# A change to a kernel

A Trainium2 kernel in raw Bass. Each change is traced through the code before it is run; then its result is given, and at the end why.

## The inputs

From the reference program:

~~~python
D_MODEL = 1024
BATCH = 1
SEQ = 256
DEPTH = 1
DEC_BATCH = 1
DEC_SEQ = 64
PAST_LEN = 512
CHUNK = 64
RET_HEADS = 4
RET_DK = 128
RET_DV = 256
RET_QK = RET_HEADS * RET_DK
RET_V = RET_HEADS * RET_DV
CONV_DIM = D_MODEL
CONV_WIDTH = 31
CONV_HIST = CONV_WIDTH - 1
N_GROUPS = 4
EXPERTS_PER_GROUP = 8
TOP_K_INNER = 2
EXPERT_FF = 512
PLE_DIM = 256
LN_EPS = 1e-5
ROPE_BASE = 10000.0
DN_ALPHA = float((2 * DEPTH) ** 0.25)
DN_BETA = float((8 * DEPTH) ** -0.25)
SPLITS = [RET_QK, 2 * RET_QK, 2 * RET_QK + RET_V, 2 * RET_QK + 2 * RET_V,
          2 * RET_QK + 2 * RET_V + 2 * CONV_DIM, 2 * RET_QK + 2 * RET_V + 2 * CONV_DIM + D_MODEL]
IN_COLS = 2 * RET_QK + 2 * RET_V + 2 * CONV_DIM + 2 * D_MODEL
kernel_name = 'retention_conformer_hmoe_stream_step'
~~~

The reference program's inputs, by name, type and shape:

~~~text
x_prompt: float32 [1, 256, 1024]
x_sample: float32 [1, 64, 1024]
p_prompt: float32 [1, 1, 256, 256]
p_sample: float32 [1, 1, 64, 256]
state_ret: float32 [1, 1, 4, 128, 256]
state_conv: float32 [1, 1, 30, 1024]
ln_in_g: float32 [1024]
ln_in_b: float32 [1024]
w_in: float32 [1, 1024, 7168]
w_ret_out: float32 [1, 1024, 1024]
conv_w: float32 [1, 31, 1024]
conv_b: float32 [1, 1024]
conv_ln_g: float32 [1, 1024]
conv_ln_b: float32 [1, 1024]
w_conv_out: float32 [1, 1024, 1024]
w_out: float32 [1, 1024, 1024]
ln1_g: float32 [1, 1024]
ln1_b: float32 [1, 1024]
w_route_g: float32 [1, 1024, 4]
b_route_g: float32 [1, 4]
w_route_e: float32 [1, 4, 1024, 8]
b_route_e: float32 [1, 4, 8]
w_exp_gate: float32 [1, 4, 8, 1024, 512]
w_exp_up: float32 [1, 4, 8, 1024, 512]
w_exp_down: float32 [1, 4, 8, 512, 1024]
w_ple_proj: float32 [1, 256, 1024]
w_ple_gate: float32 [1, 1024, 1024]
ln2_g: float32 [1, 1024]
ln2_b: float32 [1, 1024]
~~~

## The kernel

This version passes the check below. Parts that the changes do not touch are left out, as marked.

~~~python
import math
import numpy as np
import concourse.bass as bass
from concourse import mybir
D_MODEL, SEQ, DEC_SEQ, PAST_LEN, CHUNK = 1024, 256, 64, 512, 64
TOK = SEQ + DEC_SEQ
TILES = 3
ROWS = [128, 128, 64]
KT = D_MODEL // 128
HEADS, DK, DV = 4, 128, 256
CONV_W = 31
HIST = CONV_W - 1
UCOLS = HIST + SEQ + HIST + DEC_SEQ
CCOLS = UCOLS - HIST
S0 = SEQ + HIST
GROUPS, PER_GROUP = 4, 8
EXPERTS = GROUPS * PER_GROUP
FF = 512
PLE = 256
EPS = 1e-5
ALPHA = 2.0 ** 0.25
SLOTS = 64
ROUNDS = -(-TOK // SLOTS)
BIG = 1e30
CH = 2048
GLU0, QKV0, G0, GA0, RET0, GB0, CONV0, OUT0, PROJ0, GATE0, DENSE = 0, 8, 16, 20, 24, 28, 32, 36, 40, 41, 45
PER_ROUND = 6 * EXPERTS
RAW_D, RAW_X = 4, 6
C_ID, C_ONES, C_MASK = 0, 128, 256
C_XI = C_MASK + HEADS * 448
C_ZETA = C_XI + HEADS * 64
C_COS = C_ZETA + 12
C_SIN = C_COS + 192
C_IOTA = C_SIN + 192
C_EOFF = C_IOTA + 64
C_PRIO4 = C_EOFF + EXPERTS
C_PRIO8 = C_PRIO4 + 4
C_N = C_PRIO8 + 8
GAMMA = [1.0 - 2.0 ** (-5.0 - h) for h in range(HEADS)]
# ... lines 40 to 47 left out
        for first, cols in ((0, np.arange(256)), (128, np.arange(128, 256))):
# ... lines 49 to 70 left out
    def __init__(self, nc, start, size):
        self.nc, self.start, self.next, self.end = nc, start, start, start + size
    def put(self, name, shape, dt, width=4):
        size = -(-int(np.prod(shape[1:])) * width // 32) * 32
        assert self.next + size <= self.end, (name, self.next + size - self.end)
        self.next += size
        return self.nc.alloc_sbuf_tensor_at(name, list(shape), dt, offset=self.next - size)
class Chain:
    def __init__(self, engine, sem):
        self.engine, self.sem, self.n = engine, sem, 0
    def __call__(self, instruction):
        self.n += 1
        instruction.then_inc(self.sem, 1)
        self.engine.wait_ge(self.sem, self.n)
def _program(nc, wstream, x, p_t, state_ret, state_conv, consts, triangle, conv_params, route_w, route_b,
             ln_in, ln1, ln2, y, ret_p, ret_s, conv_p, conv_s):
    F, R, B16 = mybir.dt.float32, mybir.dt.float32r, mybir.dt.bfloat16
    U32, I32 = mybir.dt.uint32, mybir.dt.int32
    ALU, ACT, X = mybir.AluOpType, mybir.ActivationFunctionType, mybir.AxisListType.X
    ds = bass.ds
    y_rows = nc.dram_tensor("y_rows", [ROUNDS * EXPERTS * SLOTS, D_MODEL], F, kind="Internal").ap()
# ... lines 92 to 98 left out
    spot["ret"] = o
    def area(name, size=None, skip=0):
        return Area(nc, spot[name] + skip, size if size else sizes[name] - skip)
    a = area("fixed")
# ... lines 103 to 113 left out
    whi = a.put("w_hi", [128, 2, CH], R)
    wlo = a.put("w_lo", [128, 2, CH], R)
# ... lines 116 to 139 left out
    AT = [a.put("AT_hi", [128, KT, TOK], R), a.put("AT_lo", [128, KT, TOK], R)]
    a = area("v")
    CT = [a.put("CT_hi", [128, KT, CCOLS], R), a.put("CT_lo", [128, KT, CCOLS], R)]
# ... lines 143 to 148 left out
    a = area("h")
    h1T = [a.put("h1T_hi", [128, KT, TOK], R), a.put("h1T_lo", [128, KT, TOK], R)]
    raw_x = [Area(nc, s, CH * 4).put(f"raw_x{i}", [128, CH], F) for i, s in enumerate(
        (spot["u"], spot["u"] + CH * 4, spot["v"], spot["v"] + CH * 4, spot["v"] + 2 * CH * 4, spot["g"]))]
    a = Area(nc, spot["u"] + 2 * CH * 4, spot["v"] - spot["u"] - 2 * CH * 4)
    ln_gb = a.put("ln_gb", [128, 2, D_MODEL], F)
    pT_raw = a.put("pT_raw", [128, 2, TOK], F)
    pT = [a.put("pT_hi", [128, 2, TOK], R), a.put("pT_lo", [128, 2, TOK], R)]
    h1T_f = Area(nc, a.next, a.end - a.next).put("h1T_f", [128, KT, TOK], F)
    base_rows = a.put("base_rows", [128, TILES, D_MODEL], F)
    a = area("ga", end - spot["ga"])
    h1b = a.put("h1b", [128, 3, TILES, D_MODEL], B16, 2)
    rankm = a.put("rankm", [128, TILES, EXPERTS + 1], F)
# ... lines 162 to 177 left out
    taken = a.put("taken", [128, TILES, EXPERTS], F)
    taken16 = a.put("taken16", [128, TILES, EXPERTS], B16, 2)
    rank = a.put("rank", [128, TILES + 1, EXPERTS], F)
    wide = a.put("wide_tmp", [128, D_MODEL], F)
    gate_sig = wide[:].rearrange("p (a c) -> p a c", a=2)
    a = area("ring")
    xs = a.put("xs", [128, KT, 2, SLOTS], R)
    gcp = a.put("gate_cp", [64, FF], F)
    gsum = a.put("gate_sum", [64, FF], F)
    gsil = a.put("gate_silu", [64, FF], F)
    ucp = a.put("up_cp", [64, FF], F)
    usum = a.put("up_sum", [64, FF], F)
    act_rows = a.put("act_rows", [128, FF], F)
    aT = a.put("actT", [128, FF // 128, 2, SLOTS], R)
    ycp = a.put("y_cp", [64, D_MODEL], F)
    ysb = a.put("y_sb", [64, D_MODEL], F)
    yg = area("split").put("y_gathered", [128, 2, TILES, D_MODEL], F)
    ps = nc.alloc_psum_tensor("ps", [128, 8, 512], F)
    ident = const[:, C_ID:C_ID + 128]
    meanw = const[:, C_ONES:C_ONES + 128]
    s = {n: nc.alloc_semaphore(n) for n in (
        "x_in const_in ln_in_in conv_in state_in route_in ln1_in ple_in ln2_in "
# ... lines 200 to 209 left out
    raw_d_in = [nc.alloc_semaphore(f"raw_dense_in{i}") for i in range(RAW_D)]
    raw_x_in = [nc.alloc_semaphore(f"raw_expert_in{i}") for i in range(RAW_X)]
    def ss(name):
        return s[name]
    def triple(b):
        return (4, 5, 6) if b % 2 == 0 else (0, 1, 2)
    def chunk_of(r, e, j):
        return DENSE + r * PER_ROUND + (j if isinstance(e, int) and e == 0 else 4 + (e - 1) * 6 + j)
    block = nc.Block()
    block.__enter__()
    @block.sync
    def _(sp):
        for t in range(TILES):
            sp.dma_start(rows[0:ROWS[t], t, :], x[128 * t:128 * t + ROWS[t], :]).then_inc(ss("x_in"), 16)
        sp.dma_start(ln_in_gb[:], ln_in.unsqueeze(0).broadcast_to([128, 2, D_MODEL])).then_inc(ss("ln_in_in"), 16)
        sp.dma_start(const[:], consts).then_inc(ss("const_in"), 16)
        sp.dma_start(triu[:], triangle).then_inc(ss("const_in"), 16)
        for i in range(RAW_D):
            sp.dma_start(raw_d[:, i, :], wstream[i]).then_inc(raw_d_in[i], 16)
        with sp.Fori(1, 11) as n:
            for i in range(RAW_D):
                sp.wait_ge(ss("lo_ready"), n * RAW_D + (i - RAW_D + 1))
                sp.dma_start(raw_d[:, i, :], wstream[ds(n * RAW_D + i, 1)].rearrange("a p c -> (a p) c")).then_inc(raw_d_in[i], 16)
        sp.wait_ge(ss("m_ready"), 4)
        for l in range(4):
            sp.dma_start(raw_x[l][:], wstream[DENSE + l]).then_inc(raw_x_in[l], 16)
        for l in range(4, RAW_X):
            sp.dma_start(raw_x[l][:], wstream[DENSE + l]).then_inc(raw_x_in[l], 16)
        sp.wait_ge(ss("lo_ready"), DENSE - RAW_D)
        sp.dma_start(raw_d[:, 0, :], wstream[DENSE - 1]).then_inc(raw_d_in[0], 16)
        def fetch(r, e, j, l6):
            c = chunk_of(r, e, j)
            sp.wait_ge(ss("lo_ready"), c - RAW_X + 1)
            sp.dma_start(raw_x[l6][:], wstream[ds(chunk_of(0, e, j), 1)].rearrange("a p c -> (a p) c")).then_inc(raw_x_in[l6], 16)
        def fetch_round(r):
            if not (isinstance(r, int) and r == 0):
                for j in range(4):
                    fetch(r, 0, j, j)
                for j in range(2):
                    fetch(r, 1, j, 4 + j)
            for j in range(2, 6):
                fetch(r, 1, j, j - 2)
            with sp.Fori(2, EXPERTS) as e:
                for j in range(6):
                    fetch(r, e, j, (4 + j) % 6)
            for j in range(2):
                fetch(r, EXPERTS, j, (4 + j) % 6)
        fetch_round(0)
        sp.wait_ge(ss("more_ready"), 1)
        flag = sp.value_load(more[0:1, 0:1], min_val=0, max_val=1)
        with sp.If(flag > 0):
            with sp.Fori(1, ROUNDS) as r:
                fetch_round(r)
        for t in range(TILES):
            sp.wait_ge(ss("final_rows"), t + 1)
            sp.dma_start(y[128 * t:128 * t + ROWS[t], :], rows[0:ROWS[t], t, :]).then_inc(ss("y_out"), 16)
        sp.wait_ge(ss("y_out"), 16 * TILES)
    @block.gpsimd
    def _(pool):
# ... lines 269 to 285 left out
        def store_rows(n):
            pool.wait_ge(ss("y_ready"), n + 1)
            pool.dma_start(y_rows[ds(n * SLOTS, SLOTS), :], ysb[:]).then_inc(ss("y_stored"), 16)
            pool.wait_ge(ss("y_stored"), n * 16 + 16)
            pool.sem_inc(ss("y_free"), 1)
        with pool.Fori(0, EXPERTS) as n:
            store_rows(n)
        def gather_rows(count):
            pool.wait_ge(ss("pos_ready"), 1)
            for t in range(TILES):
                for k in range(2):
                    pool.indirect_dma_start(
                        out=yg[0:ROWS[t], k, t, :], out_offset=None, in_=y_rows[0:count, :],
                        in_offset=bass.IndirectOffsetOnAxis(ap=pos_u[0:ROWS[t], k, t:t + 1], axis=0),
                        bounds_check=count - 1).then_inc(ss("y_got"), 16)
# ... lines 301 to 309 left out
    def _(act):
        go = nc.scalar.activation
        def hi(i):
            act.wait_ge(raw_d_in[i % RAW_D], 16 * (i // RAW_D + 1))
            if i >= 2:
                act.wait_ge(ss("pe_done"), i - 1)
            go(whi[:, i % 2, :], raw_d[:, i % RAW_D, :], ACT.Copy).then_inc(ss("hi_ready"), 1)
        roots = [0]
        def root():
            roots[0] += 1
            act.wait_ge(ss("var_in"), roots[0])
            go(rstd[:], mv[:, :, 1], ACT.Sqrt).then_inc(ss("root_out"), 1)
        root()
        for k in range(KT):
            act.wait_ge(ss("hT_psum"), k + 1)
            go(hT[0][:, k, :], ps[:, k % 2, 0:TOK], ACT.Copy).then_inc(ss("hT_hi"), 1)
        def head_copies(h):
            act.wait_ge(ss("heads_T"), h + 1)
            for w in range(2):
                go(qkT[:, h % 2, w, :], ps[:, 2 * (h % 2) + w, 0:TOK], ACT.Copy).then_inc(ss("heads_copied"), 1)
        def state_copy(h):
            act.wait_ge(ss("kv_ready"), h + 1)
            go(ret_out[:, h, :], ps[:, 7, 0:DV], ACT.Copy).then_inc(ss("kv_out"), 1)
        for i in range(DENSE):
            hi(i)
# ... lines 335 to 337 left out
            if i in (14, 16):
                b = (i - 10) // 2
                act.wait_ge(ss("pe_done"), i)
                for t in range(TILES):
                    go(vrow[0:ROWS[t], t, (b - 2) * 512:(b - 1) * 512], ps[0:ROWS[t], triple(b)[t], :], ACT.Copy).then_inc(ss("v_ready"), 1)
            if i == 16:
                head_copies(0)
# ... lines 345 to 349 left out
            if 17 <= i <= 20:
                c = i - 1 - G0
                act.wait_ge(ss("pe_done"), i)
                b = 2 * ((i - 1) % 2)
                go(gT[:, 2 * c:2 * c + 2, :], ps[:, b:b + 2, 0:TOK], ACT.Sigmoid).then_inc(ss("sig_ready"), 1)
            if i == 21:
                for v in range(KT):
                    act.wait_ge(ss("at_ready"), v + 1)
                    go(AT[0][:, v, :], at_tmp[:, v % 2, :], ACT.Copy).then_inc(ss("at_hi"), 1)
            if 21 <= i <= 24 or 29 <= i <= 32:
                c, w = (i - 1 - GA0, 12 + i - 1 - GA0) if i <= 24 else (i - 1 - GB0, 20 + i - 1 - GB0)
                act.wait_ge(ss("pe_done"), i)
                act.wait_ge(ss("wide_free"), 2 + w)
                if i == 21:
                    act.wait_ge(ss("states_out"), 32)
                b = 2 * ((i - 1) % 2)
                go((sA if i <= 24 else sB)[:, 2 * c:2 * c + 2, :], ps[:, b:b + 2, 0:TOK], ACT.Sigmoid).then_inc(ss("wide_free"), 1)
            if i == 30:
                act.wait_ge(ss("centred"), 1)
                act.wait_ge(ss("conv_out1"), 32)
                go(sq[:], cT[:], ACT.Square).then_inc(ss("squared"), 1)
            if i == 31:
# ... lines 372 to 374 left out
                for j in range(KT):
                    go(cT[:, j, :], cT[:, j, :], ACT.Silu, bias=conv_par[:, j, CONV_W + 2:CONV_W + 3],
                       scale=conv_par[:, j, CONV_W + 1:CONV_W + 2]).then_inc(ss("silu_ready"), 1)
                    act.wait_ge(ss("silu_ready"), j + 1)
                    go(CT[0][:, j, :], cT[:, j, :], ACT.Copy).then_inc(ss("ct_hi"), 1)
            if 33 <= i <= 36:
                c = i - 1 - CONV0
                act.wait_ge(ss("m_ready"), c + 1)
                go(mT[0][:, 2 * c:2 * c + 2, :], sA[:, 2 * c:2 * c + 2, :], ACT.Copy).then_inc(ss("m_hi_ready"), 1)
            if i == 40:
                root()
                for k in range(KT):
                    act.wait_ge(ss("h1T_psum"), k + 1)
                    bank = 3 + 4 * (k % 2)
                    go(h1T_f[:, k, :], ps[:, bank, 0:TOK], ACT.Copy).then_inc(ss("h1T_copied"), 1)
                    go(h1T[0][:, k, :], ps[:, bank, 0:TOK], ACT.Copy).then_inc(ss("h1T_hi_s"), 1)
                act.wait_ge(ss("logT_psum"), 1)
                go(logT[:], ps[0:36, 3, 0:TOK], ACT.Identity, bias=b_route[:]).then_inc(ss("logT_ready"), 1)
# ... lines 393 to 396 left out
                act.wait_ge(ss("h1_rows"), TILES)
                go(h1b[:, 0], rows[:], ACT.Copy).then_inc(ss("part_hi"), 1)
                act.wait_ge(ss("part_rest"), 1)
                go(h1b[:, 1], base_rows[:], ACT.Copy).then_inc(ss("part_mid"), 1)
                act.wait_ge(ss("part_rest"), 2)
                go(h1b[:, 2], base_rows[:], ACT.Copy).then_inc(ss("part_last"), 1)
                act.wait_ge(ss("ple_in"), 16)
                go(pT[0][:], pT_raw[:], ACT.Copy).then_inc(ss("pT_hi_s"), 1)
            if i == 41:
                act.wait_ge(ss("pe_done"), 41)
                act.wait_ge(ss("part_rest"), 2)
                for b in range(2):
                    for t in range(TILES):
                        go(base_rows[0:ROWS[t], t, 512 * b:512 * b + 512], ps[0:ROWS[t], triple(b)[t], :], ACT.Copy).then_inc(ss("proj_evac"), 1)
            if i in (43, 44):
                b = i - 43
                act.wait_ge(ss("pe_done"), 43 + 2 * b)
                for t in range(TILES):
                    n = 3 * b + t
                    if n >= 2:
                        act.wait_ge(ss("pe_mul"), n - 1)
                    go(gate_sig[0:ROWS[t], n % 2, :], ps[0:ROWS[t], triple(b)[t], :], ACT.Sigmoid).then_inc(ss("gate_sig_s"), 1)
        act.wait_ge(ss("lo_ready"), DENSE)
        def hi_x(r, e, j, l6, n):
            act.wait_ge(raw_x_in[l6], (n + EXPERTS * r) * 16 + 16)
            c = chunk_of(r, e, j)
            act.wait_ge(ss("pe_done"), c - 1)
            go(whi[:, (DENSE + (j if isinstance(e, int) and e == 0 else j + 4)) % 2, :], raw_x[l6][:], ACT.Copy).then_inc(ss("hi_ready"), 1)
        def x_high(r, e):
            act.wait_ge(ss("x_gathered"), r * (EXPERTS + 1) + e + 1)
            go(xs[:, :, 0, :], ps[:, 0, :].rearrange("p (k s) -> p k s", k=KT), ACT.Copy).then_inc(ss("x_hi"), 1)
        def act_high(n):
            act.wait_ge(ss("act_T"), n + 1)
            go(aT[:, :, 0, :], ps[:, 3, :].rearrange("p (k s) -> p k s", k=4)[:, :, 0:SLOTS], ACT.Copy).then_inc(ss("act_hi"), 1)
        def y_copy(n, done):
            act.wait_ge(ss("pe_done"), done)
            go(ycp[:], ps[64:128, 4:6, :].rearrange("p a c -> p (a c)"), ACT.Copy).then_inc(ss("y_copied"), 1)
        def gate_copy(n, done):
            act.wait_ge(ss("pe_done"), done)
            go(gcp[:], ps[64:128, 1, :], ACT.Copy).then_inc(ss("gate_copied"), 1)
        def up_copy(n, done):
            act.wait_ge(ss("pe_done"), done)
            go(ucp[:], ps[64:128, 2, :], ACT.Copy).then_inc(ss("up_copied"), 1)
        def silu(n):
            act.wait_ge(ss("gate_summed"), n + 1)
            go(gsil[:], gsum[:], ACT.Silu).then_inc(ss("gate_silued"), 1)
        def expert(r, e, first=False, second=False):
            n = r * EXPERTS + e
            c0 = chunk_of(r, e, 0)
            f = [0] * 4 if first else [e - 1, e - 1, e, e, e, e]
            l = [0, 1, 2, 3] if first else [4, 5, 0, 1, 2, 3]
            hi_x(r, e, 0, l[0], f[0])
            hi_x(r, e, 1, l[1], f[1])
            x_high(r, e)
            if not first:
                if not second:
                    y_copy(n - 2, c0)
                act_high(n - 1)
            hi_x(r, e, 2, l[2], f[2])
            gate_copy(n, c0 + 2)
            hi_x(r, e, 3, l[3], f[3])
            if not first:
                hi_x(r, e, 4, l[4], f[4])
            up_copy(n, c0 + 4)
            silu(n)
            if not first:
                hi_x(r, e, 5, l[5], f[5])
        def rounds(r):
            expert(r, 0, first=True)
            expert(r, 1, second=True)
            with act.Fori(2, EXPERTS) as e:
                expert(r, e)
            hi_x(r, EXPERTS, 0, 4, EXPERTS - 1)
            hi_x(r, EXPERTS, 1, 5, EXPERTS - 1)
            c0 = chunk_of(r, EXPERTS, 0)
            y_copy(0, c0)
            act_high(r * EXPERTS + EXPERTS - 1)
            act.wait_ge(ss("y_ready"), r * EXPERTS + EXPERTS - 1)
            y_copy(0, c0 + 2)
        rounds(0)
        act.wait_ge(ss("more_ready"), 1)
        flag = act.value_load(more[0:1, 0:1], min_val=0, max_val=1)
        with act.If(flag > 0):
            with act.Fori(1, ROUNDS) as r:
                rounds(r)
        root()
    @block.vector
    def _(dve):
        V = nc.vector
        tt, stt, ts = V.tensor_tensor, V.scalar_tensor_tensor, V.tensor_scalar
        link = Chain(dve, ss("dve_step"))
        def lo(i):
            dve.wait_ge(ss("hi_ready"), i + 1)
            tt(wlo[:, i % 2, :], raw_d[:, i % RAW_D, :], whi[:, i % 2, :].bitcast(F), ALU.subtract).then_inc(ss("lo_ready"), 1)
        roots = [0]
        def rows_norm(gb, out_sem, out=lambda t: rows[0:ROWS[t], t, :], tmp=ln_tmp):
# ... lines 493 to 506 left out
        def eps_root():
            roots[0] += 1
            ts(mv[:, :, 1], mv[:, :, 1], EPS, None, ALU.add).then_inc(ss("var_in"), 1)
            dve.wait_ge(ss("root_out"), roots[0])
            link(V.reciprocal(rstd[:], rstd[:]))
# ... lines 512 to 518 left out
        for k in range(KT):
            dve.wait_ge(ss("hT_hi"), k + 1)
            tt(hT[1][:, k, :], ps[:, k % 2, 0:TOK], hT[0][:, k, :].bitcast(F), ALU.subtract).then_inc(ss("hT_lo"), 1)
        dve.wait_ge(ss("conv_in"), 32)
        dve.wait_ge(ss("const_in"), 32)
        taps = [(j, k) for j in range(KT) for k in range(CONV_W)]
        def conv(count):
            for j, k in taps[:count]:
                src, w = uT[:, j, k:k + CCOLS], conv_par[:, j, k:k + 1]
                if k == 0:
                    i = ts(cT[:, j, :], src, w, conv_par[:, j, CONV_W:CONV_W + 1], ALU.mult, ALU.add)
                else:
                    i = stt(out=cT[:, j, :], in0=src, scalar=w, in1=cT[:, j, :], op0=ALU.mult, op1=ALU.add)
                i.then_inc(ss("taps_done"), 1)
                dve.wait_ge(ss("taps_done"), j * CONV_W + k + 1)
            del taps[:count]
        def rotary(w, t):
# ... lines 536 to 540 left out
            A = rot[0:q, 0, :].rearrange("p (h a d) -> p h a d", h=HEADS, a=2)
# ... lines 542 to 548 left out
            dve.wait_ge(ss("row_free"), 6 + TILES * w + t + 1)
            tt(out[:, :, 0, :], A[:, :, 0, :], Bv[:, :, 0, :], ALU.subtract).then_inc(ss("qk_rows"), 1)
            tt(out[:, :, 1, :], A[:, :, 1, :], Bv[:, :, 1, :], ALU.add).then_inc(ss("qk_rows"), 1)
            dve.wait_ge(ss("qk_rows"), 2 * (TILES * w + t + 1))
        def head_scores(h):
            dve.wait_ge(ss("heads_T"), h + 1)
            for t in range(TILES):
                kr = qk[0:ROWS[t], 1, t, h * DK:(h + 1) * DK]
                ts(kr, kr, const[0:ROWS[t], C_ZETA + 4 * t + h:C_ZETA + 4 * t + h + 1], None, ALU.mult).then_inc(ss("kz_ready"), 1)
            dve.wait_ge(ss("heads_copied"), 2 * h + 1)
            tt(qx[:, h % 2, :], qkT[:, h % 2, 0, 256:320], const[:, C_XI + 64 * h:C_XI + 64 * h + 64], ALU.mult).then_inc(ss("masked"), 1)
            dve.wait_ge(ss("scores"), h + 1)
            m = C_MASK + 448 * h
            tt(sT[:, h % 2, 0:384], ps[:, 4, 0:384], const[:, m:m + 384], ALU.mult).then_inc(ss("masked"), 1)
            tt(sT[0:64, h % 2, 384:448], ps[0:64, 4, 384:448], const[0:64, m + 384:m + 448], ALU.mult).then_inc(ss("masked"), 1)
# ... lines 564 to 576 left out
        def at_part(v):
            dve.wait_ge(ss("onT_psum"), v + 1)
            tt(at_tmp[:, v % 2, :], ps[:, 5 + v % 2, 0:TOK], gT[:, v, :], ALU.mult).then_inc(ss("at_ready"), 1)
            dve.wait_ge(ss("at_hi"), v + 1)
            tt(AT[1][:, v, :], at_tmp[:, v % 2, :], AT[0][:, v, :].bitcast(F), ALU.subtract).then_inc(ss("at_lo"), 1)
        def bc(ap, shape):
            return ap.broadcast_to(shape)
        def first_max(values, prio, out, width, at_max):
            shape = [128, TILES, width]
            link(stt(out=out, in0=values, scalar=0.0, in1=bc(prio.unsqueeze(1), shape), op0=ALU.is_ge, op1=ALU.mult))
            link(V.tensor_reduce(r1[:, at_max, :], out, X, ALU.max))
            link(tt(out, out, bc(r1[:, at_max, :].unsqueeze(2), shape), ALU.is_equal))
# ... lines 589 to 601 left out
            def by_group(ap):
                return ap.rearrange("p t (g e) -> p t g e", g=GROUPS)
# ... lines 604 to 652 left out
        def gates(b):
            for t in range(TILES):
                n = 3 * b + t
                q = ROWS[t]
                dve.wait_ge(ss("gate_sig_s"), n + 1)
                br = base_rows[0:q, t, 512 * b:512 * b + 512]
                tt(br, br, gate_sig[0:q, n % 2, :], ALU.mult).then_inc(ss("pe_mul"), 1)
        def pick(r, e):
            tt(onehot[:], iota[:].unsqueeze(1).broadcast_to([128, TILES, SLOTS]),
               rankm[:, :, ds(e, 1)].broadcast_to([128, TILES, SLOTS]), ALU.is_equal).then_inc(ss("onehot_ready"), 1)
        for i in range(DENSE):
# ... lines 664 to 673 left out
            if i in (10, 12):
                dve.wait_ge(ss("pe_done"), i)
                for t in range(TILES):
                    rotary((i - 10) // 2, t)
# ... lines 678 to 689 left out
            if 25 <= i <= 28:
                c = i - 1 - RET0
                dve.wait_ge(ss("pe_done"), i)
                dve.wait_ge(ss("wide_free"), 2 + 16 + c)
                tt(sA[:, 2 * c:2 * c + 2, :], ps[:, b:b + 2, 0:TOK], sA[:, 2 * c:2 * c + 2, :], ALU.mult).then_inc(ss("wide_free"), 1)
            if 1 <= i <= 27 and i != 16:
                conv(10)
            if i == 29:
                conv(len(taps))
                dve.wait_ge(ss("mean_ready"), 1)
                tt(cT[:], cT[:], ps[:, 7, 0:CCOLS].unsqueeze(1).broadcast_to([128, KT, CCOLS]), ALU.subtract).then_inc(ss("centred"), 1)
            if i == 30:
                dve.wait_ge(ss("var_ready"), 1)
                dve.wait_ge(ss("states_out"), 32)
                ts(cstat[:], ps[:, 7, 0:CCOLS], EPS, None, ALU.add).then_inc(ss("cstd_ready"), 1)
            if i == 31:
# ... lines 706 to 708 left out
                for j in range(KT):
                    dve.wait_ge(ss("ct_hi"), j + 1)
                    tt(CT[1][:, j, :], cT[:, j, :], CT[0][:, j, :].bitcast(F), ALU.subtract).then_inc(ss("ct_lo"), 1)
            if 33 <= i <= 36:
                c = i - 1 - CONV0
                dve.wait_ge(ss("pe_done"), i)
                dve.wait_ge(ss("wide_free"), 2 + 24 + c)
                g = sB[:, 2 * c:2 * c + 2, :]
# ... lines 717 to 722 left out
                dve.wait_ge(ss("m_hi_ready"), c + 1)
                tt(mT[1][:, 2 * c:2 * c + 2, :], sA[:, 2 * c:2 * c + 2, :], mT[0][:, 2 * c:2 * c + 2, :].bitcast(F), ALU.subtract).then_inc(ss("m_lo_ready"), 1)
            if i in (38, 40):
                blk = (i - 38) // 2
                dve.wait_ge(ss("pe_done"), i)
                for t in range(TILES):
                    rr = rows[0:ROWS[t], t, 512 * blk:512 * blk + 512]
                    stt(out=rr, in0=rr, scalar=ALPHA, in1=ps[0:ROWS[t], triple(blk)[t], :], op0=ALU.mult, op1=ALU.add).then_inc(ss("out_evac"), 1)
            if i == 40:
# ... lines 732 to 734 left out
                for k in range(KT):
                    dve.wait_ge(ss("h1T_hi_s"), k + 1)
                    tt(h1T[1][:, k, :], ps[:, 3 + 4 * (k % 2), 0:TOK], h1T[0][:, k, :].bitcast(F), ALU.subtract).then_inc(ss("h1T_lo_s"), 1)
                route()
            if i in (43, 44):
                gates(i - 43)
        dve.wait_ge(ss("pe_mul"), 6)
        for t in range(TILES):
            q = ROWS[t]
            stt(out=base_rows[0:q, t, :], in0=rows[0:q, t, :], scalar=ALPHA, in1=base_rows[0:q, t, :],
                op0=ALU.mult, op1=ALU.add).then_inc(ss("base_ready"), 1)
        def lo_x(r, e, j, l6):
            c = chunk_of(r, e, j)
            dve.wait_ge(ss("hi_ready"), c + 1)
            k = (DENSE + (j if isinstance(e, int) and e == 0 else j + 4)) % 2
            tt(wlo[:, k, :], raw_x[l6][:], whi[:, k, :].bitcast(F), ALU.subtract).then_inc(ss("lo_ready"), 1)
        def x_low(n):
            dve.wait_ge(ss("x_hi"), n + 1)
            tt(xs[:, :, 1, :], ps[:, 0, :].rearrange("p (k s) -> p k s", k=KT), xs[:, :, 0, :].bitcast(F), ALU.subtract).then_inc(ss("x_lo"), 1)
        def act_low(n):
            dve.wait_ge(ss("act_hi"), n + 1)
            tt(aT[:, :, 1, :], ps[:, 3, :].rearrange("p (k s) -> p k s", k=4)[:, :, 0:SLOTS], aT[:, :, 0, :].bitcast(F), ALU.subtract).then_inc(ss("act_lo"), 1)
        def y_sum(n):
            dve.wait_ge(ss("y_copied"), n + 1)
            dve.wait_ge(ss("y_free"), n + 1)
            tt(ysb[:], ps[0:64, 4:6, :].rearrange("p a c -> p (a c)"), ycp[:], ALU.add).then_inc(ss("y_ready"), 1)
        def expert(r, e, first=False, second=False):
            n = r * EXPERTS + e
            l = [0, 1, 2, 3] if first else [4, 5, 0, 1, 2, 3]
            lo_x(r, e, 0, l[0])
            lo_x(r, e, 1, l[1])
            x_low(n)
            if not first:
                if not second:
                    y_sum(n - 2)
                act_low(n - 1)
            pick(r, e + 1)
            lo_x(r, e, 2, l[2])
            lo_x(r, e, 3, l[3])
            dve.wait_ge(ss("gate_copied"), n + 1)
            tt(gsum[:], ps[0:64, 1, :], gcp[:], ALU.add).then_inc(ss("gate_summed"), 1)
            if not first:
                lo_x(r, e, 4, l[4])
            dve.wait_ge(ss("up_copied"), n + 1)
            tt(usum[:], ps[0:64, 2, :], ucp[:], ALU.add).then_inc(ss("up_summed"), 1)
            dve.wait_ge(ss("gate_silued"), n + 1)
            dve.wait_ge(ss("up_summed"), n + 1)
            tt(act_rows[0:SLOTS, :], gsil[:], usum[:], ALU.mult).then_inc(ss("act_ready"), 1)
            if not first:
                lo_x(r, e, 5, l[5])
        def rounds(r):
            if not isinstance(r, int):
                ts(iota[:], iota[:], float(SLOTS), None, ALU.add).then_inc(ss("slots_moved"), 1)
                dve.wait_ge(ss("slots_moved"), r)
                pick(r, 0)
            expert(r, 0, first=True)
            expert(r, 1, second=True)
            with dve.Fori(2, EXPERTS) as e:
                expert(r, e)
            lo_x(r, EXPERTS, 0, 4)
            lo_x(r, EXPERTS, 1, 5)
            y_sum(r * EXPERTS + EXPERTS - 2)
            act_low(r * EXPERTS + EXPERTS - 1)
            y_sum(r * EXPERTS + EXPERTS - 1)
        link(V.memset(act_rows[SLOTS:128, :], 0.0))
        rounds(0)
        dve.wait_ge(ss("more_ready"), 1)
        flag = dve.value_load(more[0:1, 0:1], min_val=0, max_val=1)
        with dve.If(flag > 0):
            with dve.Fori(1, ROUNDS) as r:
                rounds(r)
# ... lines 806 to 816 left out
    def _(pe):
        mm, tr = nc.tensor.matmul, nc.tensor.transpose
        def three(out, wh, wl, xh, xl, first, last):
            mm(out, wh, xh, start=first, stop=False)
            mm(out, wh, xl, start=False, stop=False)
            return mm(out, wl, xh, start=False, stop=last)
        def wide(c, par, src, cols, credit):
            pe.wait_ge(ss("lo_ready"), c + 1)
            pe.wait_ge(ss("wide_free"), credit)
            w = [q[:, par, :].rearrange("p (k c) -> p k c", k=KT) for q in (whi, wlo)]
            for t in range(2):
                out = ps[:, 2 * par + t, 0:cols]
                for k in range(KT):
                    m = three(out, w[0][:, k, 128 * t:128 * t + 128], w[1][:, k, 128 * t:128 * t + 128],
                              src[0][:, k, :], src[1][:, k, :], k == 0, k == KT - 1)
            m.then_inc(ss("pe_done"), 1)
        def row_half(c, par, src, banks, first, last, k0, signal=True):
            pe.wait_ge(ss("lo_ready"), c + 1)
            w = [q[:, par, :].rearrange("p (k c) -> p k c", k=4) for q in (whi, wlo)]
            for t in range(TILES):
                q = ROWS[t]
                out = ps[0:q, banks[t], :]
                for k in range(4):
                    xh, xl = (z[:, k0 + k, 128 * t:128 * t + q] for z in src)
                    mm(out, xh, w[0][:, k, :], start=first and k == 0, stop=False)
                    mm(out, xh, w[1][:, k, :], start=False, stop=False)
                    m = mm(out, xl, w[0][:, k, :], start=False, stop=last and k == 3)
            m.then_inc(ss("pe_done"), 1)
        def transposed(out, src):
            for t in range(TILES):
                q = ROWS[t]
                m = tr(out[:, 128 * t:128 * t + q], src(t), ident[0:q, 0:q])
            return m
# ... lines 850 to 866 left out
        def heads_T(h):
            for w in range(2):
                m = transposed(ps[:, 2 * (h % 2) + w, :], lambda t: qk[0:ROWS[t], w, t, h * DK:(h + 1) * DK])
            m.then_inc(ss("heads_T"), 1)
# ... lines 871 to 959 left out
        m.then_inc(ss("rank_psum"), 1)
        def gather(r, e):
            pe.wait_ge(ss("onehot_ready"), r * (EXPERTS + 1) + e + 1)
            for k in range(KT):
                for part in range(3):
                    for t in range(TILES):
                        m = mm(ps[:, 0, SLOTS * k:SLOTS * k + SLOTS], h1b[:, part, t, 128 * k:128 * k + 128], onehot[:, t, :],
                               start=part == 0 and t == 0, stop=part == 2 and t == TILES - 1)
            m.then_inc(ss("x_gathered"), 1)
        pe.wait_ge(ss("lo_ready"), PROJ0 + 1)
        pe.wait_ge(ss("pT_lo_s"), 1)
        pe.wait_ge(ss("out_evac"), 6)
        w = [q[:, PROJ0 % 2, :].rearrange("p (k c) -> p k c", k=2) for q in (whi, wlo)]
        for b in range(2):
            for t in range(TILES):
                q = ROWS[t]
                for k in range(2):
# ... lines 977 to 980 left out
                    m = mm(out, xl, w[0][:, k, 512 * b:512 * b + 512], start=False, stop=k == 1)
        m.then_inc(ss("pe_done"), 1)
        for b in range(2):
            pe.wait_ge(ss("proj_evac"), 3 * b + 3)
            for half in range(2):
                row_half(GATE0 + 2 * b + half, (GATE0 + half) % 2, h1T, triple(b), half == 0, half == 1, 4 * half)
        pe.wait_ge(ss("part_last"), 1)
        pe.wait_ge(ss("gate_sig_s"), 6)
        gather(0, 0)
        def product(r, e, j, stat, banks, k0, kts, cols, first, last):
            pe.wait_ge(ss("lo_ready"), chunk_of(r, e, j) + 1)
            par = (DENSE + (j if isinstance(e, int) and e == 0 else j + 4)) % 2
            for k in range(kts):
                for b in range(len(banks)):
                    for n, q in enumerate((whi, wlo)):
                        wv = q[:, par, :].rearrange("p (k c) -> p k c", k=kts)
                        m = mm(ps[:, banks[b], :], stat[:, k0 + k, :, :].rearrange("p a s -> p (a s)"), wv[:, k, 512 * b:512 * b + 512],
                               start=first and k == 0 and n == 0, stop=last and k == kts - 1 and n == 1)
            m.then_inc(ss("pe_done"), 1)
        def down(r, e, j0):
            pe.wait_ge(ss("act_lo"), r * EXPERTS + e)
            for j in range(2):
                product(r, e, j0 + j, aT, (4, 5), 2 * j, 2, 1024, j == 0, j == 1)
        def expert(r, e, first=False):
            n = r * EXPERTS + e
            pe.wait_ge(ss("x_lo"), n + 1)
            for j in range(4):
                product(r, e, j, xs, (1 + j // 2,), 4 * (j % 2), 4, 512, j % 2 == 0, j % 2 == 1)
            if not first:
                down(r, e, 4)
            gather(r, e + 1)
            pe.wait_ge(ss("act_ready"), n + 1)
            for f in range(FF // 128):
                m = tr(ps[:, 3, 128 * f:128 * f + 128], act_rows[:, 128 * f:128 * f + 128], ident)
            m.then_inc(ss("act_T"), 1)
        def rounds(r):
            if not isinstance(r, int):
                gather(r, 0)
            expert(r, 0, first=True)
            with pe.Fori(1, EXPERTS) as e:
                expert(r, e)
            down(r, EXPERTS, 0)
        rounds(0)
        pe.wait_ge(ss("more_ready"), 1)
        flag = pe.value_load(more[0:1, 0:1], min_val=0, max_val=1)
        with pe.If(flag > 0):
            with pe.Fori(1, ROUNDS) as r:
                rounds(r)
    block.__exit__(None, None, None)
def _wide(w, c):
    return w[:, 256 * c:256 * c + 256].reshape(KT, 128, 256).transpose(1, 0, 2).reshape(128, CH)
def _part(w, b, half):
    return w[512 * half:512 * half + 512, 512 * b:512 * b + 512].reshape(4, 128, 512).transpose(1, 0, 2).reshape(128, CH)
def _two_rows(w):
    return w.reshape(2, 128, 1024).transpose(1, 0, 2).reshape(128, CH)
# ... lines 1036 to 1044 left out
    for first, w in ((G0, w_in[:, 2048:3072]), (GA0, w_in[:, 5120:6144]), (RET0, w_ret), (GB0, w_in[:, 6144:7168]), (CONV0, w_conv)):
        for c in range(4):
            out[first + c] = _wide(w, c)
    for first, w in ((OUT0, w_out), (GATE0, w_gate)):
# ... lines 1049 to 1064 left out
_OUTS = [("y", (TOK, D_MODEL)), ("ret_p", (HEADS, DK, DV)), ("ret_s", (HEADS, DK, DV)),
         ("conv_p", (128, KT, HIST)), ("conv_s", (128, KT, HIST))]
def kernel(**inputs):
# ... lines 1068 to 1071 left out
    def by_channel(v):
        return np.moveaxis(v.reshape(*v.shape[:-1], KT, 128), (-1, -2), (0, 1))
# ... lines 1074 to 1093 left out
    args = [nc.dram_tensor(k, list(v.shape), mybir.dt.from_np(v.dtype), kind="ExternalInput").ap() for k, v in arrays.items()]
    args += [nc.dram_tensor(k, list(shape), mybir.dt.float32, kind="ExternalOutput").ap() for k, shape in _OUTS]
    _program(nc, *args)
    r = run_bass_kernel_spmd(nc, [arrays], core_ids=[0]).results[0]
    def history(v):
        return np.ascontiguousarray(np.asarray(v).transpose(2, 1, 0).reshape(1, 1, HIST, D_MODEL))
# ... lines 1100 to 1103 left out
~~~

## The check

Each version is built for the chip and then run in the instruction-level simulator with its race detector on. The run must end, and the outputs must be finite and agree with the reference within bounds. A version can fail by a data race, a semaphore race, a deadlock, NaN or inf, wrong values, a read of memory that it has not written, or a refusal by the build. The simulator fills memory that was never written with NaN and refuses most reads of bytes that still belong to an earlier tile.

## Change 1, to the kernel above

~~~diff
--- before.py
+++ after.py
@@ -25,6 +25,7 @@
 CH = 2048
 GLU0, QKV0, G0, GA0, RET0, GB0, CONV0, OUT0, PROJ0, GATE0, DENSE = 0, 8, 16, 20, 24, 28, 32, 36, 40, 41, 45
 PER_ROUND = 6 * EXPERTS
+SPLIT = {0: 0, 1: 1, 3: 2, 4: 3}
 RAW_D, RAW_X = 4, 6
 C_ID, C_ONES, C_MASK = 0, 128, 256
 C_XI = C_MASK + HEADS * 448
@@ -152,6 +153,7 @@
         (spot["u"], spot["u"] + CH * 4, spot["v"], spot["v"] + CH * 4, spot["v"] + 2 * CH * 4, spot["g"]))]
     a = Area(nc, spot["u"] + 2 * CH * 4, spot["v"] - spot["u"] - 2 * CH * 4)
     ln_gb = a.put("ln_gb", [128, 2, D_MODEL], F)
+    pT_at = a.next
     pT_raw = a.put("pT_raw", [128, 2, TOK], F)
     pT = [a.put("pT_hi", [128, 2, TOK], R), a.put("pT_lo", [128, 2, TOK], R)]
     h1T_f = Area(nc, a.next, a.end - a.next).put("h1T_f", [128, KT, TOK], F)
@@ -181,15 +183,21 @@
     wide = a.put("wide_tmp", [128, D_MODEL], F)
     gate_sig = wide[:].rearrange("p (a c) -> p a c", a=2)
     a = area("ring")
+    whi_x = [a.put(f"w_hi_x{i}", [128, CH], R) for i in range(2)]
+    wlo_x = [a.put(f"w_lo_x{i}", [128, CH], R) for i in range(2)]
+    hi_slot = [whi_x[0][:], whi_x[1][:], whi[:, 1, :], whi[:, 0, :]]
+    lo_slot = [wlo_x[0][:], wlo_x[1][:], wlo[:, 1, :], wlo[:, 0, :]]
+    a = area("h")
     xs = a.put("xs", [128, KT, 2, SLOTS], R)
     gcp = a.put("gate_cp", [64, FF], F)
     gsum = a.put("gate_sum", [64, FF], F)
     gsil = a.put("gate_silu", [64, FF], F)
-    ucp = a.put("up_cp", [64, FF], F)
     usum = a.put("up_sum", [64, FF], F)
     act_rows = a.put("act_rows", [128, FF], F)
     aT = a.put("actT", [128, FF // 128, 2, SLOTS], R)
     ycp = a.put("y_cp", [64, D_MODEL], F)
+    a = Area(nc, pT_at, 7680)
+    ucp = a.put("up_cp", [64, FF], F)
     ysb = a.put("y_sb", [64, D_MODEL], F)
     yg = area("split").put("y_gathered", [128, 2, TILES, D_MODEL], F)
     ps = nc.alloc_psum_tensor("ps", [128, 8, 512], F)
@@ -215,6 +223,16 @@
         return (4, 5, 6) if b % 2 == 0 else (0, 1, 2)
     def chunk_of(r, e, j):
         return DENSE + r * PER_ROUND + (j if isinstance(e, int) and e == 0 else 4 + (e - 1) * 6 + j)
+    def split_of(r, e, j):
+        return DENSE + r * 4 * EXPERTS + (SPLIT[j] if isinstance(e, int) and e == 0 else 3 + (e - 1) * 4 + SPLIT[j])
+    def slot_of(e, j):
+        return SPLIT[j] if isinstance(e, int) and e == 0 else (3 + SPLIT[j]) % 4
+    def raw_of(e, j):
+        if isinstance(e, int) and e == 0:
+            return j, 0
+        return (4 + j) % 6, (e - 1 if j < 2 else e)
+    def round_start(r):
+        return DENSE + r * PER_ROUND
     block = nc.Block()
     block.__enter__()
     @block.sync
@@ -237,23 +255,33 @@
             sp.dma_start(raw_x[l][:], wstream[DENSE + l]).then_inc(raw_x_in[l], 16)
         sp.wait_ge(ss("lo_ready"), DENSE - RAW_D)
         sp.dma_start(raw_d[:, 0, :], wstream[DENSE - 1]).then_inc(raw_d_in[0], 16)
-        def fetch(r, e, j, l6):
-            c = chunk_of(r, e, j)
-            sp.wait_ge(ss("lo_ready"), c - RAW_X + 1)
-            sp.dma_start(raw_x[l6][:], wstream[ds(chunk_of(0, e, j), 1)].rearrange("a p c -> (a p) c")).then_inc(raw_x_in[l6], 16)
+        def fetch(r, e, j):
+            slot = raw_of(e, j)[0]
+            sp.dma_start(raw_x[slot][:], wstream[ds(chunk_of(0, e, j), 1)].rearrange("a p c -> (a p) c")).then_inc(raw_x_in[slot], 16)
         def fetch_round(r):
             if not (isinstance(r, int) and r == 0):
+                sp.wait_ge(ss("pe_done"), round_start(r))
                 for j in range(4):
-                    fetch(r, 0, j, j)
+                    fetch(r, 0, j)
                 for j in range(2):
-                    fetch(r, 1, j, 4 + j)
+                    fetch(r, 1, j)
             for j in range(2, 6):
-                fetch(r, 1, j, j - 2)
+                if j - 2 in SPLIT:
+                    sp.wait_ge(ss("lo_ready"), split_of(r, 0, j - 2) + 1)
+                else:
+                    sp.wait_ge(ss("pe_done"), chunk_of(r, 0, j - 2) + 1)
+                fetch(r, 1, j)
+            def after_same(e, j):
+                if j in SPLIT:
+                    sp.wait_ge(ss("lo_ready"), split_of(r, e, j) - 3)
+                else:
+                    sp.wait_ge(ss("pe_done"), chunk_of(r, e, j) - 5)
+                fetch(r, e, j)
             with sp.Fori(2, EXPERTS) as e:
                 for j in range(6):
-                    fetch(r, e, j, (4 + j) % 6)
+                    after_same(e, j)
             for j in range(2):
-                fetch(r, EXPERTS, j, (4 + j) % 6)
+                after_same(EXPERTS, j)
         fetch_round(0)
         sp.wait_ge(ss("more_ready"), 1)
         flag = sp.value_load(more[0:1, 0:1], min_val=0, max_val=1)
@@ -417,62 +445,63 @@
                         act.wait_ge(ss("pe_mul"), n - 1)
                     go(gate_sig[0:ROWS[t], n % 2, :], ps[0:ROWS[t], triple(b)[t], :], ACT.Sigmoid).then_inc(ss("gate_sig_s"), 1)
         act.wait_ge(ss("lo_ready"), DENSE)
-        def hi_x(r, e, j, l6, n):
-            act.wait_ge(raw_x_in[l6], (n + EXPERTS * r) * 16 + 16)
+        def hi_x(r, e, j):
+            slot, fills = raw_of(e, j)
+            act.wait_ge(raw_x_in[slot], (fills + EXPERTS * r) * 16 + 16)
             c = chunk_of(r, e, j)
-            act.wait_ge(ss("pe_done"), c - 1)
-            go(whi[:, (DENSE + (j if isinstance(e, int) and e == 0 else j + 4)) % 2, :], raw_x[l6][:], ACT.Copy).then_inc(ss("hi_ready"), 1)
-        def x_high(r, e):
-            act.wait_ge(ss("x_gathered"), r * (EXPERTS + 1) + e + 1)
+            if isinstance(e, int) and e == 0:
+                act.wait_ge(ss("pe_done"), round_start(r) - (1 if isinstance(r, int) else 0))
+            elif isinstance(e, int) and e == 1 and j == 0:
+                act.wait_ge(ss("pe_done"), round_start(r))
+            elif isinstance(e, int) and e == 1:
+                act.wait_ge(ss("pe_done"), chunk_of(r, 0, {1: 0, 3: 1, 4: 3}[j]) + 1)
+            else:
+                act.wait_ge(ss("pe_done"), c - 5)
+            go(hi_slot[slot_of(e, j)], raw_x[slot][:], ACT.Copy).then_inc(ss("hi_ready"), 1)
+        def x_high(n, done):
+            act.wait_ge(ss("x_gathered"), n + 1)
+            act.wait_ge(ss("pe_done"), done)
             go(xs[:, :, 0, :], ps[:, 0, :].rearrange("p (k s) -> p k s", k=KT), ACT.Copy).then_inc(ss("x_hi"), 1)
         def act_high(n):
             act.wait_ge(ss("act_T"), n + 1)
             go(aT[:, :, 0, :], ps[:, 3, :].rearrange("p (k s) -> p k s", k=4)[:, :, 0:SLOTS], ACT.Copy).then_inc(ss("act_hi"), 1)
-        def y_copy(n, done):
+        def y_copy(done):
             act.wait_ge(ss("pe_done"), done)
             go(ycp[:], ps[64:128, 4:6, :].rearrange("p a c -> p (a c)"), ACT.Copy).then_inc(ss("y_copied"), 1)
-        def gate_copy(n, done):
-            act.wait_ge(ss("pe_done"), done)
+        def expert(r, e, first=False, second=False, last=False):
+            n = r * EXPERTS + e
+            c0 = chunk_of(r, e, 0)
+            hi_x(r, e, 0)
+            hi_x(r, e, 1)
+            if first:
+                x_high(n, round_start(r))
+            else:
+                if not second:
+                    y_copy(c0)
+                act_high(n - 1)
+            hi_x(r, e, 3)
+            act.wait_ge(ss("pe_done"), c0 + 2)
             go(gcp[:], ps[64:128, 1, :], ACT.Copy).then_inc(ss("gate_copied"), 1)
-        def up_copy(n, done):
-            act.wait_ge(ss("pe_done"), done)
-            go(ucp[:], ps[64:128, 2, :], ACT.Copy).then_inc(ss("up_copied"), 1)
-        def silu(n):
+            if not first:
+                hi_x(r, e, 4)
             act.wait_ge(ss("gate_summed"), n + 1)
             go(gsil[:], gsum[:], ACT.Silu).then_inc(ss("gate_silued"), 1)
-        def expert(r, e, first=False, second=False):
-            n = r * EXPERTS + e
-            c0 = chunk_of(r, e, 0)
-            f = [0] * 4 if first else [e - 1, e - 1, e, e, e, e]
-            l = [0, 1, 2, 3] if first else [4, 5, 0, 1, 2, 3]
-            hi_x(r, e, 0, l[0], f[0])
-            hi_x(r, e, 1, l[1], f[1])
-            x_high(r, e)
-            if not first:
-                if not second:
-                    y_copy(n - 2, c0)
-                act_high(n - 1)
-            hi_x(r, e, 2, l[2], f[2])
-            gate_copy(n, c0 + 2)
-            hi_x(r, e, 3, l[3], f[3])
-            if not first:
-                hi_x(r, e, 4, l[4], f[4])
-            up_copy(n, c0 + 4)
-            silu(n)
-            if not first:
-                hi_x(r, e, 5, l[5], f[5])
+            act.wait_ge(ss("pe_done"), c0 + 4)
+            go(ucp[:], ps[64:128, 2, :], ACT.Copy).then_inc(ss("up_copied"), 1)
+            if not last:
+                x_high(n + 1, c0 + 4)
         def rounds(r):
             expert(r, 0, first=True)
             expert(r, 1, second=True)
-            with act.Fori(2, EXPERTS) as e:
+            with act.Fori(2, EXPERTS - 1) as e:
                 expert(r, e)
-            hi_x(r, EXPERTS, 0, 4, EXPERTS - 1)
-            hi_x(r, EXPERTS, 1, 5, EXPERTS - 1)
+            expert(r, EXPERTS - 1, last=True)
+            hi_x(r, EXPERTS, 0)
             c0 = chunk_of(r, EXPERTS, 0)
-            y_copy(0, c0)
+            y_copy(c0)
             act_high(r * EXPERTS + EXPERTS - 1)
             act.wait_ge(ss("y_ready"), r * EXPERTS + EXPERTS - 1)
-            y_copy(0, c0 + 2)
+            y_copy(c0 + 2)
         rounds(0)
         act.wait_ge(ss("more_ready"), 1)
         flag = act.value_load(more[0:1, 0:1], min_val=0, max_val=1)
@@ -743,11 +772,10 @@
             q = ROWS[t]
             stt(out=base_rows[0:q, t, :], in0=rows[0:q, t, :], scalar=ALPHA, in1=base_rows[0:q, t, :],
                 op0=ALU.mult, op1=ALU.add).then_inc(ss("base_ready"), 1)
-        def lo_x(r, e, j, l6):
-            c = chunk_of(r, e, j)
-            dve.wait_ge(ss("hi_ready"), c + 1)
-            k = (DENSE + (j if isinstance(e, int) and e == 0 else j + 4)) % 2
-            tt(wlo[:, k, :], raw_x[l6][:], whi[:, k, :].bitcast(F), ALU.subtract).then_inc(ss("lo_ready"), 1)
+        def lo_x(r, e, j):
+            dve.wait_ge(ss("hi_ready"), split_of(r, e, j) + 1)
+            k = slot_of(e, j)
+            tt(lo_slot[k], raw_x[raw_of(e, j)[0]][:], hi_slot[k].bitcast(F), ALU.subtract).then_inc(ss("lo_ready"), 1)
         def x_low(n):
             dve.wait_ge(ss("x_hi"), n + 1)
             tt(xs[:, :, 1, :], ps[:, 0, :].rearrange("p (k s) -> p k s", k=KT), xs[:, :, 0, :].bitcast(F), ALU.subtract).then_inc(ss("x_lo"), 1)
@@ -758,30 +786,31 @@
             dve.wait_ge(ss("y_copied"), n + 1)
             dve.wait_ge(ss("y_free"), n + 1)
             tt(ysb[:], ps[0:64, 4:6, :].rearrange("p a c -> p (a c)"), ycp[:], ALU.add).then_inc(ss("y_ready"), 1)
-        def expert(r, e, first=False, second=False):
+        def expert(r, e, first=False, second=False, last=False):
             n = r * EXPERTS + e
-            l = [0, 1, 2, 3] if first else [4, 5, 0, 1, 2, 3]
-            lo_x(r, e, 0, l[0])
-            lo_x(r, e, 1, l[1])
-            x_low(n)
-            if not first:
+            lo_x(r, e, 0)
+            lo_x(r, e, 1)
+            if first:
+                x_low(n)
+                pick(r, 1)
+                link(V.memset(act_rows[SLOTS:128, :], 0.0))
+            else:
                 if not second:
                     y_sum(n - 2)
                 act_low(n - 1)
-            pick(r, e + 1)
-            lo_x(r, e, 2, l[2])
-            lo_x(r, e, 3, l[3])
+            lo_x(r, e, 3)
             dve.wait_ge(ss("gate_copied"), n + 1)
             tt(gsum[:], ps[0:64, 1, :], gcp[:], ALU.add).then_inc(ss("gate_summed"), 1)
             if not first:
-                lo_x(r, e, 4, l[4])
+                lo_x(r, e, 4)
             dve.wait_ge(ss("up_copied"), n + 1)
             tt(usum[:], ps[0:64, 2, :], ucp[:], ALU.add).then_inc(ss("up_summed"), 1)
             dve.wait_ge(ss("gate_silued"), n + 1)
             dve.wait_ge(ss("up_summed"), n + 1)
             tt(act_rows[0:SLOTS, :], gsil[:], usum[:], ALU.mult).then_inc(ss("act_ready"), 1)
-            if not first:
-                lo_x(r, e, 5, l[5])
+            if not last:
+                x_low(n + 1)
+                pick(r, e + 2)
         def rounds(r):
             if not isinstance(r, int):
                 ts(iota[:], iota[:], float(SLOTS), None, ALU.add).then_inc(ss("slots_moved"), 1)
@@ -789,14 +818,13 @@
                 pick(r, 0)
             expert(r, 0, first=True)
             expert(r, 1, second=True)
-            with dve.Fori(2, EXPERTS) as e:
+            with dve.Fori(2, EXPERTS - 1) as e:
                 expert(r, e)
-            lo_x(r, EXPERTS, 0, 4)
-            lo_x(r, EXPERTS, 1, 5)
+            expert(r, EXPERTS - 1, last=True)
+            lo_x(r, EXPERTS, 0)
             y_sum(r * EXPERTS + EXPERTS - 2)
             act_low(r * EXPERTS + EXPERTS - 1)
             y_sum(r * EXPERTS + EXPERTS - 1)
-        link(V.memset(act_rows[SLOTS:128, :], 0.0))
         rounds(0)
         dve.wait_ge(ss("more_ready"), 1)
         flag = dve.value_load(more[0:1, 0:1], min_val=0, max_val=1)
@@ -987,28 +1015,39 @@
         pe.wait_ge(ss("part_last"), 1)
         pe.wait_ge(ss("gate_sig_s"), 6)
         gather(0, 0)
-        def product(r, e, j, stat, banks, k0, kts, cols, first, last):
-            pe.wait_ge(ss("lo_ready"), chunk_of(r, e, j) + 1)
-            par = (DENSE + (j if isinstance(e, int) and e == 0 else j + 4)) % 2
+        def product(r, e, j, stat, banks, k0, kts, first, last, whole=False):
+            slot, fills = raw_of(e, j)
+            if whole:
+                pe.wait_ge(raw_x_in[slot], (fills + EXPERTS * r) * 16 + 16)
+                parts = (raw_x[slot][:],)
+            else:
+                pe.wait_ge(ss("lo_ready"), split_of(r, e, j) + 1)
+                parts = (hi_slot[slot_of(e, j)], lo_slot[slot_of(e, j)])
             for k in range(kts):
+                rows_k = stat[:, k0 + k, :, :].rearrange("p a s -> p (a s)")
                 for b in range(len(banks)):
-                    for n, q in enumerate((whi, wlo)):
-                        wv = q[:, par, :].rearrange("p (k c) -> p k c", k=kts)
-                        m = mm(ps[:, banks[b], :], stat[:, k0 + k, :, :].rearrange("p a s -> p (a s)"), wv[:, k, 512 * b:512 * b + 512],
-                               start=first and k == 0 and n == 0, stop=last and k == kts - 1 and n == 1)
+                    for n, q in enumerate(parts):
+                        wv = q.rearrange("p (k c) -> p k c", k=kts)
+                        m = mm(ps[:, banks[b], :], rows_k.bitcast(F) if whole else rows_k, wv[:, k, 512 * b:512 * b + 512],
+                               start=first and k == 0 and n == 0, stop=last and k == kts - 1 and n == len(parts) - 1)
             m.then_inc(ss("pe_done"), 1)
         def down(r, e, j0):
             pe.wait_ge(ss("act_lo"), r * EXPERTS + e)
-            for j in range(2):
-                product(r, e, j0 + j, aT, (4, 5), 2 * j, 2, 1024, j == 0, j == 1)
-        def expert(r, e, first=False):
+            if not (isinstance(e, int) and e == 1):
+                pe.wait_ge(ss("y_ready"), r * EXPERTS + e - 1)
+            product(r, e, j0, aT, (4, 5), 0, 2, True, False)
+            product(r, e, j0 + 1, aT, (4, 5), 2, 2, False, True, whole=True)
+        def expert(r, e, first=False, last=False):
             n = r * EXPERTS + e
             pe.wait_ge(ss("x_lo"), n + 1)
-            for j in range(4):
-                product(r, e, j, xs, (1 + j // 2,), 4 * (j % 2), 4, 512, j % 2 == 0, j % 2 == 1)
+            product(r, e, 0, xs, (1,), 0, 4, True, False)
+            product(r, e, 1, xs, (1,), 4, 4, False, True)
+            product(r, e, 2, xs, (2,), 0, 4, True, False, whole=True)
+            if not last:
+                gather(r, e + 1)
+            product(r, e, 3, xs, (2,), 4, 4, False, True)
             if not first:
                 down(r, e, 4)
-            gather(r, e + 1)
             pe.wait_ge(ss("act_ready"), n + 1)
             for f in range(FF // 128):
                 m = tr(ps[:, 3, 128 * f:128 * f + 128], act_rows[:, 128 * f:128 * f + 128], ident)
@@ -1017,8 +1056,9 @@
             if not isinstance(r, int):
                 gather(r, 0)
             expert(r, 0, first=True)
-            with pe.Fori(1, EXPERTS) as e:
+            with pe.Fori(1, EXPERTS - 1) as e:
                 expert(r, e)
+            expert(r, EXPERTS - 1, last=True)
             down(r, EXPERTS, 0)
         rounds(0)
         pe.wait_ge(ss("more_ready"), 1)
~~~

### Trace

1. The hunks in order.
- `SPLIT` names four of six chunks that get a hi/lo pair.
- `pT_at` marks the start of `pT_raw`.
- The ring area now holds `whi_x` and `wlo_x`. `xs`, `gcp`, `gsum`, `gsil`, `usum`, `act_rows`, `aT` and `ycp` move to area "h", and `ucp` and `ysb` go over pT.
- `split_of`, `slot_of`, `raw_of` and `round_start` are new index functions.
- SP: `fetch` waits on `lo_ready` or `pe_done`.
- ACT: `hi_x` has new waits, `x_high` moves to the end of the expert, and the last expert is peeled.
- DVE: `lo_x` uses slots, `x_low` and `pick` move later, and the `act_rows` memset moves from before `rounds(0)` into `expert(first=True)`.
- PE: `product` gains `whole`, `down` waits `y_ready`, and the gather moves before product 3.

2. Space. Ring: 4 x 8192 = 32768 bytes. Its size is in a left-out line; four raw dense buffers need the same number. Area h: 4096 + 3 x 2048 + 2048 + 2048 + 2048 + 4096 = 20480, and the two `h1T` tensors take 2 x 8 x 320 x 4 = 20480. pT: 2560 + 5120 = 7680 against 2048 + 4096 = 6144. The sums that can be formed fit.

3. Are old bytes still in use? `h1T` is last read by chunk 44, which brings `pe_done` to 45. `x_high(n, round_start(r))` waits 45 before writing `xs`. The DVE memset follows `x_low`, which waits `x_hi`, so it is behind the same 45. pT is last read by chunk 40, and `ucp` is written after `pe_done` 49. For the ring, ACT waits `lo_ready` 45 before its first `hi_x`. These closings stand for the printed tensors.

4. Split counts. Expert 0 has 3 splits, experts 1 to 31 have 4 each, and the tail has 1: 3 + 124 + 1 = 128 = 4 x 32. `split_of(0, 32, 0) + 1` = 45 + 3 + 124 + 1 = 173 = 45 + 128. The numbering matches a round.

5. Slot reuse. Slots run 0, 1, 2 for expert 0 and 3, 0, 1, 2 afterwards. For e = 2, j = 0, c = 55, the wait is `pe_done` 50, and the earlier holder is chunk 49, finished at 50. Expert 1 waits for chunks (0,0), (0,1) and (0,3). At the start, slot 2 is `whi[:, 1]`, last read by chunk 43, and the wait is 44. Slot 3 is `whi[:, 0]`, last read by 44, and the wait is 45. All are covered.

6. Raw slots. Slot 0 gets expert 0's j = 0, then j = 2 of experts 1 to 31: 32 fills, index e. Slot 4 gets j = 0 of experts 1 to 32, index e - 1. SP refills slot 0 at (2,2), c = 57, after `pe_done` 52, and chunk (1,2) = 51 finishes at 52. At (2,0) it waits `lo_ready` 45 + 7 - 3 = 49, which is split (1,0), index 48, plus one. Each refill is behind the final reader.

7. PE operands. A `whole` product uses fp32 `raw_x` with `rows_k.bitcast(F)`: both sides fp32, 128 stationary and 512 moving columns, one bank. Start and stop flags span j = 0,1 in bank 1, 2,3 in bank 2, and the down pair in banks 4 and 5. Rows 0-63 and 64-127 still hold the hi and lo partial sums.

8. Gather. Gather e+1 in bank 0 comes after PE waited `x_lo` n+1, so the old bank contents have been read. `x_high(n + 1, c0 + 4)` waits for products 0 to 3 before changing `xs`. Picks: 0, 1, then e+2 for e = 0..30, 33 per round, which matches `r * (EXPERTS + 1)`. Gathers are 32 per round, which matches `x_gathered >= n + 1`. `pick(r, e + 2)` follows `x_low(n + 1)`, hence gather e+1 is complete.

9. `down` waits `y_ready >= r * EXPERTS + e - 1`. At e = 2 it needs 1, from `y_sum(0)` in DVE's expert 2, fed by `y_copy(c0)` at `pe_done` 55, which PE reaches at the end of expert 1's down. No cycle arises. Bank 3: transposes of n follow `act_lo` n, so n-1 has been read.

10. The moved memset is `link(V.memset(act_rows[SLOTS:128, :], 0.0))`. What does `link` count? `Chain.__call__` does `self.n += 1` in Python while the code is traced, increments `dve_step` by 1 and waits `self.n`. Before the change this line ran exactly once, outside every runtime block. Now `expert(r, 0, first=True)` is traced in `rounds(0)` and a second time in `with dve.If(flag > 0): with dve.Fori(1, ROUNDS) as r: rounds(r)`.

11. Numbers. Let N be the count after the round-0 memset. Tracing the conditional body sets `link.n` to N + 1. When `flag` is 0 that body never executes, and `dve_step` stays at N. The next `link` call traces a wait for N + 2, while its own increment only brings the semaphore to N + 1. Nothing else printed increments `dve_step`, so the vector engine would wait for ever.

12. Is there a later `link`? The lines after DVE's loop are left out. ACT ends with `root()`, which waits `var_in` for one more count, and `var_in` is raised in DVE's `eps_root`, whose next call is `link(V.reciprocal(rstd[:], rstd[:]))`. The final norm therefore reaches `link` after the conditional. `final_rows` then never arrives, and SP waits too.

13. If `flag` is 1 instead, ROUNDS = 5 makes four trips. `dve_step` is N + 4 after the loop while the builder counts N + 1. Later waits are already met by older increments, so the final norm's same-engine read-after-write steps lose their order; the Trainium skill's Vector engine page says such a read needs a semaphore. Which branch runs depends on routing: 320 tokens x 2 picks over 32 experts average 20 rows against 64 slots, so the extra rounds should usually be skipped.

14. Weighing. Slots, counts and banks close. The chain count fails on both branches: a hang when no further round is needed, an ordering fault when one is. The likelier branch is the skipped one, so the expected first failure is a DVE wait in the last normalisation that is never satisfied.

Verdict before the run: it deadlocks (chance of passing: 4 in 100).

### Result

The version deadlocked.

~~~text
DeadlockException: Deadlock detected!
simulate(): machine quiescent with 18 timeline(s) still parked — deadlock:
  core 0 I-1305: parked on SemWait { wait: SyncWait { sync_type: semaphore, id: 151, ant_name: Some("var_in"), wait_mode: sem_ge_imm, wait_value: Some(7), wait_reg: None }, receive_overhead_ns: 8 }
  core 0 I-2802: parked on SemWait { wait: SyncWait { sync_type: semaphore, id: 203, ant_name: Some("dve_step"), wait_mode: sem_ge_imm, wait_value: Some(130), wait_reg: None }, receive_overhead_ns: 7 }
  core 0 I-448: parked on SemWait { wait: SyncWait { sync_type: semaphore, id: 201, ant_name: Some("final_rows"), wait_mode: sem_ge_imm, wait_value: Some(1), wait_reg: None }, receive_overhead_ns: 0 }
[cut]
~~~

## Trying a fix

Steps 10 to 12 found it. I-2802 waits `dve_step` 130, which is N + 2 with N = 128; I-1305 (`var_in` 7) and I-448 (`final_rows` 1) follow. The memset must be traced once, in round 0 only, still after `x_low(n)` because `act_rows` overlays `h1T`.

~~~diff
--- before.py
+++ after.py
@@ -794,5 +794,6 @@
                 x_low(n)
                 pick(r, 1)
-                link(V.memset(act_rows[SLOTS:128, :], 0.0))
+                if isinstance(r, int):
+                    link(V.memset(act_rows[SLOTS:128, :], 0.0))
             else:
                 if not second:
~~~

The conditional body then traces no `link`, so the next wait is for 129 and its own increment reaches it. Rows 64 to 127 of `act_rows` should stay zero for later rounds, since the printed products write only `act_rows[0:SLOTS, :]`. No space or other count changes. The remaining risk is a fault in the final norm or gather, or a race that the deadlock hid; round 0 evidently ran through, so passing is likely. Chance of passing: 88 in 100.

The patched version passed the check.

The pass confirms that one counted memset in round 0 removes the deadlock and gives right values; the patched version was not run on a chip. It cures the fault and gives up only the repeated memset of later rounds, which was not needed. The conditional rounds were evidently skipped, so no run tested them. The memset did not have to stay after `x_low(n)`. It could also stand before `rounds(0)` with no new wait: `gates(1)` makes DVE wait for `gate_sig_s`, which ACT raises there only after `pe_done` 45, and by then `h1T` has been read.

## Why change 1 failed

The rule comes from the code of `Chain.__call__`: a count kept while the program is built must equal the increments that are executed, whichever branch runs. Before the change the memset stood before `rounds(0)`, outside every runtime block, so it was traced once and executed once. By that code a chip taking the skipped branch would hang too (not run).

The trace in hindsight. Steps 10 to 12 decided it, and they hold. Step 12 named `link(V.reciprocal(rstd[:], rstd[:]))` as the coming link. With the last `var_in` increment still missing, the stop was likely at a link before that increment, in left-out lines. The deadlock settles step 13's doubt about the branch: a shortfall of `dve_step` fits the skipped body, since four trips would give N + 4. The taken branch's ordering fault was not run, and the patched version traces no `link` in that body. Step 2's ring size rested on unseen lines, and step 8's first pick for round 0 is unseen.

To carry over. When an instruction wrapped in a helper that counts at build time moves into a function also traced under a runtime `If` or `Fori`, compare the Python count with the executed increments for the skipped branch and for each trip, up to the next wait outside.
